# A change to a kernel

A Trainium2 kernel in raw Bass. Each change is traced through the code before it is run; then its result is given, and at the end why.

## The inputs

From the reference program:

~~~python
D_MODEL = 1024
BATCH = 1
SEQ = 1024
DEPTH = 2
GRID_W = 64
CTX_LEN = 256
D_MIX = 1024
HEAD_DIM = 64
EPS = 1e-6
A_GROUPS = 4
A_WIDTH = A_GROUPS * HEAD_DIM
CHUNK = 128
B_HEADS = 8
B_KV_HEADS = 2
B_GROUP = B_HEADS // B_KV_HEADS
B_WIDTH = B_HEADS * HEAD_DIM
B_KV_WIDTH = B_KV_HEADS * HEAD_DIM
Q_BLOCK = 128
ATTN_SCALE = HEAD_DIM ** -0.5
ROPE_THETA = 10000.0
HALF_ROT = HEAD_DIM // 2
ROPE_FREQS = HALF_ROT // 2
C_HEADS = 4
C_WIDTH = C_HEADS * HEAD_DIM
M_CHUNK = 128
F_BIAS_LO = 3.0
F_BIAS_HI = 6.0
SPLIT_SIZES = (A_WIDTH, A_WIDTH, A_WIDTH,
               B_WIDTH, B_KV_WIDTH, B_KV_WIDTH, B_WIDTH,
               C_WIDTH, C_WIDTH, C_WIDTH, C_WIDTH, C_WIDTH, 4 * C_HEADS)
D_IN = 3 * A_WIDTH + 2 * B_WIDTH + 2 * B_KV_WIDTH + 5 * C_WIDTH + 4 * C_HEADS
DEPTH_2 = 1
GLA_HEADS = 4
GLA_DK = 128
GLA_DV = 256
GLA_RANK = 16
GLA_TAU = 16.0
GLA_CHUNK = 64
GLA_QK = GLA_HEADS * GLA_DK
GLA_V = GLA_HEADS * GLA_DV
RET_HEADS = 4
RET_DK = 128
RET_DV = 256
def setup_inputs(seed=0):
    out = dict(first_inputs(seed))
    for name, value in second_inputs(seed + 1).items():
        if name != "x":
            out[name + "_2"] = value
    return out
def setup_inputs(seed=0):
    import zlib
    import numpy as np
    out = dict(_drawn_inputs(seed))
    spreads = {}
    factors = {'b_s': 8.0,
     'g_q': 8.0,
     'g_k': 8.0,
     'g_head': 5.52,
     'b_router_group_2': 3.547,
     'b_router_expert_2': 3.763}
    for name, (base, spread) in spreads.items():
        noise = np.random.default_rng([zlib.crc32(name.encode()), seed]).standard_normal(out[name].shape)
        drawn = base * np.exp(spread * noise) if base else spread * noise
        out[name] = __import__('jax').numpy.asarray(drawn.astype(out[name].dtype))
    for name, factor in factors.items():
        out[name] = (out[name] * factor).astype(out[name].dtype)
    return out
~~~

## The kernel

This version passes the check below. Parts that the changes do not touch are left out, as marked.

~~~python
from contextlib import ExitStack
import numpy as np
import concourse.bass as bass
from concourse import mybir
F32 = mybir.dt.float32
I32 = mybir.dt.int32
U32 = mybir.dt.uint32
ALU = mybir.AluOpType
ACT = mybir.ActivationFunctionType
AX = mybir.AxisListType.X
NC_T = 2
NL_T = 8
NT = NC_T + NL_T
T = NT * 128
# ... lines 15 to 26 left out
    def by(self, *key):
        self.n += self.step
        assert self.at.setdefault(key, self.n) == self.n, key
        return self.sem, self.step
    def of(self, *key):
        return self.sem, (self.at[key] if self.counted else self.at.get(key, 1))
# ... lines 33 to 39 left out
    def seq(self, e, ins):
        self.n += 1
        ins.then_inc(self.sem, 1)
        e.wait_ge(self.sem, self.n)
# ... lines 44 to 57 left out
def mm(e, out, pairs):
    n = len(pairs)
    for i, (l, r) in enumerate(pairs):
        ins = e.matmul(out, l, r, start=(i == 0), stop=(i == n - 1))
    return ins
def turn(e, pairs, idn):
    for o, i in pairs:
        ins = e.transpose(o, i, idn)
    return ins
def tile(t):
    return slice(t * 128, (t + 1) * 128)
# ... lines 69 to 72 left out
        self.arena, self.at = arena, 0
# ... lines 74 to 83 left out
def lockstep(units):
    units = list(units)
    while units:
        units = [u for u in units if next(u, units) is not units]
def staggered(units):
    before = None
    for u in units:
        for x in (u, before, u, before):
            if x is not None:
                next(x, None)
        before = u
    next(before, None)
    next(before, None)
def program(nc, I, out):
    with ExitStack() as ctx:
        arena = ctx.enter_context(nc.sbuf_tensor("arena", [128, ARENA], F32))
        psum = ctx.enter_context(nc.psum_tensor("psum", [128, 8, 512], F32))
# ... lines 101 to 106 stand in the diff
            s = Signal(ctx.enter_context(nc.semaphore(name)), step)
            every.append(s)
# ... lines 109 to 113 left out
        def landed(name):
            return signal(name, 16)
        P = [psum[:, i, :] for i in range(8)]
# ... lines 117 to 122 left out
        vo, ao, go = own("vector_step"), own("scalar_step"), own("gpsimd_step")
# ... lines 124 to 129 left out
        def all_met(e, stage):
            for n in met:
                e.wait_ge(*met[n].of(stage))
        al = Arena(arena)
        ident, ones, sel4, bsel, small = al(128), al(128), al(4, 128), al(128), al(64)
# ... lines 135 to 163 left out
        proj, turned, prod = signal("pe_projected"), signal("pe_turned"), signal("pe_multiplied")
        acop, aexp, arst = signal("a_copied"), signal("a_exponentials"), signal("a_rstd")
        vsta, vcop, vmul = signal("v_statistics"), signal("v_copied"), signal("v_products")
        gmul = signal("g_products")
        const_in, stage_in = landed("constants_landed"), landed("stage_constants_landed")
        rows_in = [landed(f"rows_landed{t}") for t in range(NT)]
        stored = [landed(f"rows_stored{i}") for i in range(2)]
        rope_in = [landed(f"rope_landed{i}") for i in range(2)]
        hn_out = [landed(f"hn_stored{i}") for i in range(NL_T)]
        xg_in = [landed(f"tokens_landed{i}") for i in range(3)]
        dn_in = [landed(f"down_landed{i}") for i in range(4)]
        yb_out = [landed(f"block_stored{i}") for i in range(3)]
# ... lines 176 to 181 stand in the diff
                             (gns[:, 2, :], I["norm_mix"]), (nf, I["norm_ffn"]), (badd[0], I["b_ada"][0]),
# ... lines 183 to 190 left out
        def v_setup(e):
            e.memset(ones, 1.0).then_inc(*vmul.by("ones"))
            e.memset(bsel, 0.0)
            e.memset(sel4, 0.0).then_inc(*vmul.by("sel"))
# ... lines 195 to 201 left out
        def a_setup(e):
            e.wait_ge(*const_ready())
            for i in range(2):
                if i:
                    e.wait_ge(*vmul.of("silu", 0))
                e.activation(ctmp, cvec[:, i], ACT.Exp, scale=-1.0).then_inc(*aexp.by("silu", i))
        def ada_src(n, g):
            return I["w_ada"][n][g] if n < 2 else I["w_ada2"][g]
        def g_pad(e, n, pad):
            go.seq(e, e.memset(pad, 0.0))
            e.wait_ge(*vmul.of("silu", 0 if n < 2 else 1))
            e.tensor_copy(pad[:, :, 0:2], cvec[:, 0 if n < 2 else 1]).then_inc(*gmul.by("pad", n))
        def pe_ada(e, n, g, pad, bank):
            w = weight(("ada", n, g), 512)
            e.wait_ge(*w_ready(("ada", n, g)))
            e.wait_ge(*gmul.of("pad", n))
# ... lines 218 to 222 left out
        def v_ada_row(e, n, g, mrow, bank):
# ... lines 224 to 226 left out
            e.tensor_copy(mrow, bank.rearrange("p (j c) -> p j c", j=4)).then_inc(*vcop.by("ada", n, g))
        def pe_ada_turn(e, n, g, mrow, bank):
            e.wait_ge(*vcop.of("ada", n, g))
# ... lines 230 to 237 left out
        al.at = top
        xnT, Y = al(8, T), al(NT, 1024)
        AM, gates_b = al(8, 2), al(16)
# ... lines 241 to 267 left out
        def v_am(e, l):
            X, xT, scale, M, ss, sq = norm_parts(l)
# ... lines 270 to 276 left out
        def a_norm(e, l):
            X, xT, scale, bias, ss, sq = norm_parts(l)
# ... lines 279 to 289 left out
            for t in range(NT):
                v = 1 if t < NC_T else 0
                e.wait_ge(*turned.of("norm", l, t, 0))
                for j in range(4):
                    ins = e.activation(xT[:, j, tile(t)], P[2 * (t % 4)][:, tile(j)], ACT.Identity,
                                       bias=bias[:, j, v:v + 1], scale=scale[:, j, v:v + 1])
                ins.then_inc(*acop.by("norm", l, t))
        def v_norm(e, l):
            X, xT, scale, bias, ss, sq = norm_parts(l)
            e.wait_ge(*arst.of("ss", l))
            e.tensor_scalar(ss, ss, 1.0 / 1024, 1e-6, ALU.mult, ALU.add).then_inc(*vsta.by("norm", l))
# ... lines 301 to 313 left out
        def g_norm(e, l):
            X, xT, scale, bias, ss, sq = norm_parts(l)
# ... lines 316 to 319 left out
        def pe_norm(e, l):
            X, xT, scale, bias, ss, sq = norm_parts(l)
# ... lines 322 to 328 left out
        al.at = keep
# ... lines 330 to 334 left out
        def gm_pair(l, p):
            return [t for t in (2 * p, 2 * p + 1) if t in tiles_of(l)]
# ... lines 337 to 372 left out
        def a_gm(e, l):
            for p in range(NT // 2 + 1):
                if p:
# ... lines 376 to 391 left out
                    for t in ts:
                        e.wait_ge(*vsta.of("gmzlog", l, t))
                        e.activation(t4a[:, t % 2, :], t4a[:, t % 2, :], ACT.Exp).then_inc(*aexp.by("gmzs", l, t))
                if p < NT // 2:
                    for t in (2 * p, 2 * p + 1):
                        e.wait_ge(*proj.of("gm1", l, t))
                        e.activation(KV[:, t, :], P[t % 2][:, 256:512], ACT.Copy).then_inc(*acop.by("kv", l, t))
                        if t in tiles_of(l):
# ... lines 400 to 405 left out
                            e.activation(vu[:, t % 4, :], P[2 + t % 2], ACT.Copy).then_inc(*acop.by("gmx", l, t))
# ... lines 407 to 465 left out
        def v_gm(e, l):
            for p in range(NT // 2):
                lockstep([v_gm_tile(e, l, t) for t in gm_pair(l, p)])
        al.at = keep
# ... lines 470 to 476 stand in the diff
            all_met(e, ("gm", l))
            e.dma_start(rope, I["k_rope1"]).then_inc(*stage_in.by("rope", l))
            e.dma_start(gqk[:, 0, :], I["g_q"][l].partition_broadcast(128)).then_inc(*stage_in.by("g_q", l))
            e.dma_start(gqk[:, 1, :], I["g_k"][l].partition_broadcast(128)).then_inc(*stage_in.by("qk", l))
            load_w(e, ("in", l, 5), I["w_in"][5][l], 512, proj.of("gm1", l, NT - 1))
        def qk_parts(t, kind):
            n = 2 if kind == "k" else 8
# ... lines 484 to 486 left out
        def qk_kinds(l, t):
            return ("k", "q") if t in tiles_of(l) else ("k",)
        def pe_qk(e, l):
            w = weight(("in", l, 2), 512)
            e.wait_ge(*w_ready(("in", l, 2)))
            def tail(t):
                yield
# ... lines 494 to 500 stand in the diff
                    e.wait_ge(*vmul.of("qk", l, t, "q"))
                    if t - 2 in tiles_of(l):
                        e.wait_ge(*acop.of("qT", l, t - 2))
                    turn(e, [(P[4 + t % 2][:, tile(j)], qs[:, t % 4, tile(j)]) for j in range(4)], ident
# ... lines 505 to 516 left out
        def a_qk(e, l):
            def norm(t, kind):
                n, x_, y_, z_, st = qk_parts(t, kind)
                e.wait_ge(*vsta.of("qk", l, t, kind))
                ao.seq(e, e.activation(st, st, ACT.Ln))
                e.activation(st, st, ACT.Exp, scale=-0.5).then_inc(*arst.by("qk", l, t, kind))
            for p in range(NT // 2 + 1):
                ts, before = (2 * p, 2 * p + 1), (2 * p - 2, 2 * p - 1)
                if p < NT // 2:
                    for t in ts:
                        if t in tiles_of(l):
# ... lines 528 to 530 left out
                            e.activation(qs[:, t % 4, :], P[t % 2], ACT.Copy).then_inc(*acop.by("q", l, t))
                if p:
                    for t in before:
                        e.wait_ge(*turned.of("k", l, t))
                        e.activation(kT[:, :, tile(t)], P[2 + t % 2][:, 0:256].rearrange("p (g t) -> p g t", g=2),
                                     ACT.Copy).then_inc(*acop.by("kT", l, t))
                    for t in before:
                        if t in tiles_of(l):
                            e.wait_ge(*turned.of("q", l, t))
# ... lines 540 to 558 stand in the diff
                    x5 = x_.rearrange("p (h r s f) -> p h r s f", h=n, r=2, s=2)
                    z5 = z_.rearrange("p (h r s f) -> p h r s f", h=n, r=2, s=2)
                    s5 = rope[:, t - NC_T, 64:128].rearrange("p (r s f) -> p r s f", r=2, s=2)
                    e.wait_ge(*vsta.of("qkn", l, t, kind))
                    e.wait_ge(*stage_in.of("qk", l))
                    for r in range(2):
                        for s in range(2):
# ... lines 566 to 574 stand in the diff
                n, x_, y_, z_, st = qk_parts(t, kind)
                x3 = x_.rearrange("p (h d) -> p h d", h=n)
                y3 = y_.rearrange("p (h d) -> p h d", h=n)
                e.wait_ge(*gmul.of("sq", l, t, kind))
                m = vo.did(e.tensor_reduce(st, y3, AX, ALU.add))
                yield
                e.wait_ge(*m)
                e.tensor_scalar(st, st, 1.0 / 64, 1e-6, ALU.mult, ALU.add).then_inc(*vsta.by("qk", l, t, kind))
                yield
                e.wait_ge(*arst.of("qk", l, t, kind))
                m = vo.did(e.tensor_tensor(x3, x3, bc(st, 64), ALU.mult))
                yield
                e.wait_ge(*m)
                ins = e.tensor_tensor(x3, x3, mid(gqk[:, 0 if kind == "q" else 1, :], n), ALU.mult)
                if t >= NC_T:
                    ins.then_inc(*vsta.by("qkn", l, t, kind))
                    yield
                    e.wait_ge(*vsta.of("qkn", l, t, kind))
                    m = vo.did(e.tensor_tensor(y3, x3, mid(rope[:, t - NC_T, 0:64], n), ALU.mult))
                    yield
                    e.wait_ge(*m)
                    e.wait_ge(*gmul.of("rot", l, t, kind))
                    ins = e.tensor_tensor(x_, y_, z_, ALU.add)
                ins.then_inc(*vmul.by("qk", l, t, kind))
# ... lines 599 to 615 stand in the diff
            e.wait_ge(*w_ready(("in", l, 5)))
            for t in gm_pair(l, p):
                for n, w in ((0, w3), (1, w5)):
                    if t - 1 in tiles_of(l):
                        e.wait_ge(*vmul.of("gate", l, t - 1, n))
                    mm(e, P[6 + n], [(xnT[:, k, tile(t)], w[:, k, :]) for k in range(8)]
                       ).then_inc(*proj.by("gate", l, t, n))
        def a_gate(e, l, p):
            for t in gm_pair(l, p):
                t1, t2 = t1g[:, t % 2, :], t2g[:, t % 2, :]
                for n, x, x1 in ((0, t1, t1), (1, t2, t2[:, 0:256])):
                    e.wait_ge(*proj.of("gate", l, t, n))
                    if t - 2 in tiles_of(l):
                        e.wait_ge(*vmul.of("gate", l, t - 2, n))
# ... lines 630 to 635 stand in the diff
                e.wait_ge(*aexp.of("gate", l, t, 0))
                v_logsig(e, t1, P[6], t1).then_inc(*vsta.by("gatelog", l, t, 0))
                e.wait_ge(*aexp.of("gates", l, t, 0))
                e.tensor_tensor(Y[:, t, 256:768], P[6], t1, ALU.mult).then_inc(*vmul.by("gate", l, t, 0))
                e.wait_ge(*aexp.of("gate", l, t, 1))
                vo.seq(e, v_logsig(e, t2, P[7], t2))
                e.tensor_tensor(t2[:, 0:256], t2[:, 0:256], t2[:, 256:512], ALU.add).then_inc(*vsta.by("gatelog", l, t, 1))
# ... lines 643 to 648 stand in the diff
        mrow1 = KV[:, 0:4, 0:128]
# ... lines 650 to 678 left out
        def pe_att(e, l):
            units = att_units(l)
# ... lines 681 to 684 left out
            def turn_P(u, g):
                take(g % 2)
                n = att_tiles(l, u) * 128
                turn(e, [(P[5 + g % 2][:, tile(2 * j + r)], Pm[:, u % 2, r * n + (2 * g + j) * 128:r * n + (2 * g + j + 1) * 128])
                         for j in range(2) for r in range(2)], ident).then_inc(*turned.by("P", l, u, g))
                bank_free[g % 2] = copied_P(l, u, g)
            def turn_values(u):
                e.wait_ge(*acop.of("values", l, u))
                take(1)
                turn(e, [(P[6][:, 0:128], Of[:, u % 2, :])], ident).then_inc(*turned.by("values", l, u))
                bank_free[1] = vmul.of("att", l, u)
            for u in range(len(units) + 2):
                if u < len(units):
# ... lines 698 to 701 left out
                    for r, a_, b_ in score_parts(l, u):
                        if (r, a_, n) == (1, 0, T):
                            e.wait_ge(*prod.of("scores", l, u, 0, T))
                        ins = e.matmul(att_scores(l, u, r)[:, a_:b_], qT[64 * r:64 * r + 64, h // 2, tile(t)],
                                       kT[64 * r:64 * r + 64, h // 4, a_:b_], start=True, stop=True)
                        if (r, b_) in ((0, T), (0, n - 256), (1, 256)) or n < T:
                            ins.then_inc(*prod.by("scores", l, u, r, b_))
# ... lines 709 to 741 left out
        def v_att(e, l):
            units = att_units(l)
            for u in range(len(units) + 2):
# ... lines 745 to 759 left out
                if 0 < u <= len(units):
                    for g in range(3, att_tiles(l, u - 1) // 2):
                        e.wait_ge(*turned.of("P", l, u - 1, g))
                        e.tensor_copy(PT[:, half(g)], P[5 + g % 2]).then_inc(*vcop.by("PT", l, u - 1, g))
# ... lines 764 to 778 left out
        def a_att(e, l):
            units = att_units(l)
            for u in range(len(units) + 1):
                if u:
                    for g in range(min(3, att_tiles(l, u - 1) // 2)):
                        e.wait_ge(*turned.of("P", l, u - 1, g))
                        e.activation(PT[:, half(g)], P[5 + g % 2], ACT.Copy).then_inc(*acop.by("PT", l, u - 1, g))
                if u < len(units):
                    n, st = att_tiles(l, u) * 128, sts[:, u % 4, :]
                    if u > 1:
                        e.wait_ge(*turned.of("P", l, u - 2, att_tiles(l, u - 2) // 2 - 1))
                    for r in range(2):
                        e.wait_ge(*vsta.of("att", l, u, r))
                        e.activation(Pm[:, u % 2, r * n:(r + 1) * n], att_scores(l, u, r), ACT.Exp, bias=st[:, 2 + r:3 + r],
                                     scale=0.125, accum_out=st[:, 4 + r:5 + r]).then_inc(*aexp.by("att", l, u, r))
                if u:
# ... lines 795 to 798 left out
                    e.activation(Of[:, v % 2, :], P[7][:, 0:128], ACT.Copy).then_inc(*acop.by("values", l, v))
        al.at = keep
        kc, va, qkT = al(NT, 256), al(NT, 4, 65), al(4, T)
        graw, gcol, LILF = al(2, 256), al(2, 2, 64), al(2, T)
# ... lines 803 to 819 stand in the diff
            e.wait_ge(*w_ready(("in", l, 4)))
            e.wait_ge(*w_ready(("in", l, 6)))
# ... lines 822 to 870 stand in the diff
            return l < DEPTH - 1 or c >= NC_T
        def rows4(d):
            return slice(32 * d, 32 * d + 4)
# ... lines 874 to 907 stand in the diff
                to, frm, m3 = by_chunk(stack[r, :]), by_chunk(NM[r, :]), by_chunk(M[r, :])
# ... lines 909 to 916 left out
                ins = e.tensor_tensor(by_chunk(stack[64 + 32 * d:68 + 32 * d, :]), by_chunk(Wd[r, :]),
                                      bc(frm[:, :, 0 if d else 127], 128), ALU.add)
            ins.then_inc(*vsta.by("stack", l))
            e.wait_ge(*vsta.of("stack", l))
            for d in range(2):
                r = rows4(d)
                ends = by_chunk(stack[r, :])[:, :, 0 if d else 127]
                ins = e.tensor_tensor(dx[r], bc(ends, 4), mid(ident[r, 32 * d:32 * d + 4], NT), ALU.mult)
            ins.then_inc(*vsta.by("ends", l))
# ... lines 926 to 935 stand in the diff
                e.activation(colA[:, c0:c0 + n], P[c0 // 4][:, 0:n * 128].rearrange("p (c g x) -> p c g x", c=n, g=4)[:, :, :, 0:4],
                             ACT.Exp)
# ... lines 938 to 940 left out
            for d in range(2):
                e.activation(colM[:, :, d, :], m3[:, :, 32 * d:32 * d + 4], ACT.Exp, scale=-1.0)
# ... lines 943 to 947 left out
        def pe_gates(e, l):
            e.wait_ge(*vsta.of("nm", l))
# ... lines 950 to 953 left out
            e.wait_ge(*vsta.of("stack", l))
# ... lines 955 to 966 left out
        def g_gates(e, l):
            e.memset(stack, 0.0).then_inc(*gmul.by("stack", l))
# ... lines 969 to 971 left out
        def g_keys(e, l, d, n):
            c = scan_order(d)[n]
            if n < NT - 1:
                e.tensor_tensor(kw[:, d, n % 2, :].rearrange("p (h n) -> p h n", h=4),
                                kc[:, c, :].rearrange("p (h n) -> p h n", h=4), bc(colA[:, c, 2 + d, :], 64), ALU.mult
                                ).then_inc(*gmul.by("kw", l, d, n))
        def second(d, n):
            m = scan_order(1 - d).index(scan_order(d)[n])
            return m if m < n else None
        def step_of(l, d, n):
            c = scan_order(d)[n]
# ... lines 983 to 996 stand in the diff
                for j in range(2):
                    for r in range(2):
                        p = 64 * r
                        e.matmul(pr[r][:, tile(j)], qkT[p:p + 64, 2 + j, cs], qkT[p:p + 64, j, cs], start=True, stop=True)
# ... lines 1001 to 1021 left out
            if n < NT - 1:
                kw3 = kw[:, d, n % 2, :].rearrange("p (h n) -> p h n", h=4)
                e.wait_ge(*gmul.of("kw", l, d, n))
                for h in range(4):
                    p, j = 64 * (h % 2), h // 2
                    ins = e.matmul(pO[p:p + 64, 260 + j * 65:325 + j * 65], kw3[:, h, :], va[:, c, h, :], start=True, stop=True)
            ins.then_inc(*prod.by("out", l, d, n))
            yield
# ... lines 1030 to 1047 stand in the diff
                    ins = e.tensor_tensor(n4[:, :, r, :], pr[r][:, 256:386].rearrange("p (j n) -> p j n", j=2), bc(g2, 65), ALU.mult)
                ins.then_inc(*vmul.by("inter", l, d, n))
            yield
            if full:
                e.wait_ge(*aexp.of("arg", l, d, n))
                for r in range(2):
                    D4 = Dm[:, d, :].rearrange("p (j r t) -> p j r t", j=2, r=2)[:, :, r, :]
# ... lines 1055 to 1066 left out
            if full:
                e.wait_ge(*vmul.of("inter", l, d, n))
                e.tensor_tensor(nd[:, d, :], pO[:, 0:260], nd[:, d, :], ALU.add).then_inc(*vmul.by("num", l, d, n))
# ... lines 1070 to 1082 left out
            if full and second(d, n) is not None:
                e.wait_ge(*gmul.of("sq", l, d, n))
                vo.seq(e, e.tensor_reduce(s_[:, 4:8], sqb[:, d, :].rearrange("p (h n) -> p h n", h=4), AX, ALU.add))
                e.tensor_scalar(s_[:, 4:8], s_[:, 4:8], 1.0 / 64, 1e-6, ALU.mult, ALU.add).then_inc(*vsta.by("hn", l, d, n))
        def a_step(e, l, d, n):
            c, cs, full, full1 = step_of(l, d, n)
            if full:
                e.wait_ge(*vsta.of("arg", l, d, n))
                for h in range(4):
                    ins = e.activation(Dm[:, d, tile(h)], Dm[:, d, tile(h)], ACT.Exp, bias=colW[:, c, d, h:h + 1])
                ins.then_inc(*aexp.by("arg", l, d, n))
# ... lines 1094 to 1097 left out
            if full and second(d, n) is not None:
# ... lines 1099 to 1101 left out
                e.activation(s_, s_, ACT.Exp, scale=-0.5).then_inc(*arst.by("hn", l, d, n))
        def g_step(e, l, d, n):
            c, cs, full, full1 = step_of(l, d, n)
# ... lines 1105 to 1111 left out
            if full and second(d, n) is not None:
# ... lines 1113 to 1115 left out
                e.tensor_tensor(sqb[:, d, :], HF[:, c, :], HF[:, c, :], ALU.mult).then_inc(*gmul.by("sq", l, d, n))
            yield
            if full and second(d, n) is not None:
# ... lines 1119 to 1121 left out
                e.wait_ge(*stage_in.of("g_head", l))
                go.seq(e, e.tensor_tensor(HF[:, c, :], HF[:, c, :], gh, ALU.mult))
                e.tensor_tensor(Y[:, c, 768:1024], HF[:, c, :], Y[:, c, 768:1024], ALU.mult).then_inc(*gmul.by("y", l, d, n))
# ... lines 1125 to 1132 left out
        al.at = top
        yT = al(8, T)
        al.at = keep
# ... lines 1136 to 1249 left out
        al.at = top
# ... lines 1251 to 1254 left out
        al.at = work
# ... lines 1256 to 1268 left out
        al.at = work
# ... lines 1270 to 1335 left out
        def a_gla_in(e, h):
            e.wait_ge(*stage_in.of("wlr", h))
            for d, b_ in ((0, bf), (1, bb)):
                for n, (a0, a1) in enumerate(COLS3):
                    e.wait_ge(*proj.of("z", h, d, n))
                    e.activation(b_[:, a0:a1], P[3 * d + n][:, 0:a1 - a0], ACT.Identity,
                                 bias=bz[:, 4 * d + h:4 * d + h + 1]).then_inc(*acop.by("z", h, d, n))
# ... lines 1343 to 1375 left out
        def gla_sums(d):
            b_ = bb if d else bf
# ... lines 1378 to 1524 left out
        def pe_gla_out(e, h, c):
            hf, cc, i = (c - NC_T) // 4, (c - NC_T) % 4, c % 2
            yield
            b, cs = P[3 + i][:, 0:256], tile(cc)
# ... lines 1529 to 1645 left out
        al.at = ret_work
# ... lines 1647 to 1694 left out
        al.at = ret_work
# ... lines 1696 to 1938 left out
        al.at = ret_work
# ... lines 1940 to 2021 left out
        def a_hn(e):
            for t in range(NL_T):
                e.wait_ge(*turned.of("hn", t, 0))
                for j in range(4):
                    ins = e.activation(OT[:, j, tile(t)], P[2 * (t % 4)][:, tile(j)], ACT.Identity,
                                       bias=MOD2[:, 24 + j, 0:1], scale=AF[:, j:j + 1])
# ... lines 2028 to 2036 left out
        al.at = ret_work
# ... lines 2038 to 2237 left out
        def a_turn(e, n):
# ... lines 2239 to 2241 left out
            for j in range(4):
                ins = e.activation(xb[n % 2][:, j, :], P[0][:, tile(j)], ACT.Identity, bias=MOD2[:, 24 + j, 0:1],
                                   scale=AF[:, j:j + 1])
# ... lines 2245 to 2314 left out
        al.at = ret_work
# ... lines 2316 to 2541 left out
def second_inputs(r, x):
# ... lines 2543 to 2549 left out
    part = [np.arange(o[i], o[i + 1]) for i in range(12)]
    gq, gk, gv, gg, lf, lb, rq, rk, rv, rg, mg, mr = part
# ... lines 2552 to 2578 left out
def _constants():
# ... lines 2580 to 2592 left out
    r["k_mneg"] = np.tile(neg, (1, 1, 4))
    rst = np.ones((128, T), np.float32)
# ... lines 2595 to 2619 left out
    lf, lb = np.log1p(-np.exp2(-5.0 - h)), np.log1p(-np.exp2(-5.5 - h))
# ... lines 2621 to 2698 left out
~~~

## The check

Each version is built for the chip and then run in the instruction-level simulator with its race detector on. The run must end, and the outputs must be finite and agree with the reference within bounds. A version can fail by a data race, a semaphore race, a deadlock, NaN or inf, wrong values, a read of memory that it has not written, or a refusal by the build. The simulator fills memory that was never written with NaN and refuses most reads of bytes that still belong to an earlier tile.

## Change 1, to the kernel above

~~~diff
--- before.py
+++ after.py
@@ -101,6 +101,7 @@
         X1 = nc.dram_tensor("x1_scratch", [T, 1024], F32, kind="Internal").ap()
         X2 = nc.dram_tensor("x2_scratch", [1024, 1024], F32, kind="Internal").ap()
         HN = nc.dram_tensor("hn_scratch", [1024, 1024], F32, kind="Internal").ap()
+        NMD = nc.dram_tensor("gate_rows_scratch", [8, T], F32, kind="Internal").ap()
         YB = nc.dram_tensor("yb_scratch", [NB * 128, 1024], F32, kind="Internal").ap()
         every = []
         def signal(name, step=1):
@@ -176,6 +177,8 @@
         y1_in = [landed(f"first_rows_landed{i}") for i in range(NL_T)]
         y2_in = [landed(f"second_rows_landed{i}") for i in range(3)]
         fin_out = landed("output_stored")
+        nm_out = landed("gate_rows_stored")
+        nm_in = [landed(f"gate_rows_landed{i}") for i in range(4)]
         def sp_setup(e):
             for dst, src in ((ident, I["k_ident"]),
                              (gns[:, 0, :], I["g_norm"][0]), (gns[:, 1, :], I["g_norm"][1]),
@@ -470,7 +473,7 @@
         KV, kT, qT = al(NT, 256), al(2, T), al(4, T)
         mark = al.at
         rope, gqk = al(NL_T, 128), al(2, 64)
-        qs, t1b, t2b, kds, stb = al(4, 512), al(2, 512), al(2, 512), al(2, 2, 128), al(2, 16)
+        qs, t1b, t2b, kds, stb = al(4, 512), al(2, 512), al(2, 512), al(4, 2, 128), al(2, 16)
         t1g, t2g = al(2, 512), al(2, 512)
         def sp_qk(e, l):
             load_w(e, ("in", l, 3), I["w_in"][3][l], 512, proj.of("gm0", l, NT - 1))
@@ -494,7 +497,7 @@
                 e.wait_ge(*vcop.of("kdup", l, t))
                 if t - 2 >= 0:
                     e.wait_ge(*acop.of("kT", l, t - 2))
-                turn(e, [(P[2 + t % 2][:, tile(g)], kds[:, t % 2, g, :]) for g in range(2)], ident
+                turn(e, [(P[2 + t % 2][:, tile(g)], kds[:, t % 4, g, :]) for g in range(2)], ident
                      ).then_inc(*turned.by("k", l, t))
                 yield
                 if t in tiles_of(l):
@@ -540,19 +543,24 @@
                             e.activation(qT[:, :, tile(t)], P[4 + t % 2].rearrange("p (g t) -> p g t", g=4), ACT.Copy
                                          ).then_inc(*acop.by("qT", l, t))
                 if p < NT // 2:
-                    for kind in ("k", "q"):
+                    if p == 0:
                         for t in ts:
-                            if kind in qk_kinds(l, t):
-                                norm(t, kind)
-                    a_gate(e, l, p)
+                            norm(t, "k")
+                    for t in gm_pair(l, p):
+                        norm(t, "q")
+                    units = a_gate(e, l, p)
+                    next(units, None)
+                    if p + 1 < NT // 2:
+                        for t in (2 * p + 2, 2 * p + 3):
+                            norm(t, "k")
+                    next(units, None)
         def g_qk(e, l):
             def part(t, kind):
                 n, x_, y_, z_, st = qk_parts(t, kind)
                 if kind == "q":
-                    e.wait_ge(*vmul.of("qk", l, t, "k"))
                     e.wait_ge(*acop.of("q", l, t))
-                elif t >= 2:
-                    e.wait_ge(*vmul.of("qk", l, t - 2, qk_kinds(l, t - 2)[-1]))
+                if t >= 2 or kind == "q":
+                    e.wait_ge(*(vmul.of("qk", l, t, "k") if kind == "q" else vmul.of("qk", l, t - 2, qk_kinds(l, t - 2)[-1])))
                 e.tensor_tensor(y_, x_, x_, ALU.mult).then_inc(*gmul.by("sq", l, t, kind))
                 yield
                 if t >= NC_T:
@@ -566,9 +574,11 @@
                             ins = e.tensor_tensor(z5[:, :, r, s, :], x5[:, :, r, 1 - s, :], mid(s5[:, r, s, :], n), ALU.mult)
                     ins.then_inc(*gmul.by("rot", l, t, kind))
                 yield
+            lockstep([part(t, "k") for t in (0, 1)])
             for p in range(NT // 2):
-                for kind in ("k", "q"):
-                    lockstep([part(t, kind) for t in (2 * p, 2 * p + 1) if kind in qk_kinds(l, t)])
+                lockstep([part(t, "q") for t in gm_pair(l, p)])
+                if p + 1 < NT // 2:
+                    lockstep([part(t, "k") for t in (2 * p + 2, 2 * p + 3)])
         def v_qk(e, l):
             e.wait_ge(*stage_in.of("qk", l))
             def part(t, kind):
@@ -599,17 +609,21 @@
                 yield
                 if kind == "k":
                     k3 = KV[:, t, 0:128].rearrange("p (g d) -> p g d", g=2)
-                    kd4 = kds[:, t % 2].rearrange("p g (r d) -> p g r d", r=2)
+                    kd4 = kds[:, t % 4].rearrange("p g (r d) -> p g r d", r=2)
                     e.wait_ge(*vmul.of("qk", l, t, "k"))
-                    if t >= 2:
-                        e.wait_ge(*turned.of("k", l, t - 2))
+                    if t >= 4:
+                        e.wait_ge(*turned.of("k", l, t - 4))
                     e.tensor_copy(kd4[:, :, 0, :], k3)
                     e.tensor_copy(kd4[:, :, 1, :], k3).then_inc(*vcop.by("kdup", l, t))
                     yield
+            lockstep([part(t, "k") for t in (0, 1)])
             for p in range(NT // 2):
-                for kind in ("k", "q"):
-                    lockstep([part(t, kind) for t in (2 * p, 2 * p + 1) if kind in qk_kinds(l, t)])
-                v_gate(e, l, p)
+                lockstep([part(t, "q") for t in gm_pair(l, p)])
+                units = v_gate(e, l, p)
+                next(units, None)
+                if p + 1 < NT // 2:
+                    lockstep([part(t, "k") for t in (2 * p + 2, 2 * p + 3)])
+                next(units, None)
         def pe_gate(e, l, p):
             w3, w5 = weight(("in", l, 3), 512), weight(("in", l, 5), 512)
             e.wait_ge(*w_ready(("in", l, 3)))
@@ -630,6 +644,7 @@
                     a_log1p(e, x, P[6 + n]).then_inc(*aexp.by("gate", l, t, n))
                     e.wait_ge(*vsta.of("gatelog", l, t, n))
                     e.activation(x1, x1, ACT.Exp).then_inc(*aexp.by("gates", l, t, n))
+                yield
         def v_gate(e, l, p):
             for t in gm_pair(l, p):
                 t1, t2 = t1g[:, t % 2, :], t2g[:, t % 2, :]
@@ -643,6 +658,7 @@
                 e.wait_ge(*aexp.of("gates", l, t, 1))
                 e.tensor_tensor(Y[:, t, 768:1024], P[7][:, 256:512], t2[:, 0:256], ALU.mult
                                 ).then_inc(*vmul.by("gate", l, t, 1))
+                yield
         al.at = mark
         Pm, PT, sts = al(2, 2 * T), al(2 * T), al(4, 8)
         Of, pad1 = al(2, 128), al(8, 32)
@@ -803,17 +819,17 @@
         LI, LF = LILF[0:36, 0, :], LILF[0:36, 1, :]
         C0, kw, nd, colW, gh = al(2, 2, 130), al(2, 2, 256), al(2, 260), al(NT, 2, 4), al(256)
         colA, colM, dec1, dx, scst = al(NT, 4, 4), al(NT, 2, 4), al(2, NT, 2), al(NT, 4), al(2, 8)
-        gb = gates_b[0:36]
+        gb, B_, M_ = gates_b[0:36], al(T), al(T)
         al.at = top
-        B_, M_, stack, rst, HF = al(T), al(T), al(T), al(T), al(NT, 256)
+        stack, HF, NMb = al(T), al(NT, 256), al(2, 2, 512)
         mneg, Dm, sqb = al(2, 512), al(2, 512), al(2, 256)
         assert al.at <= top + 8 * T
         B, M, NM, Wd = B_[0:36, :], M_[0:36, :], B_[0:36, :], LI
         def sp_ml(e, l):
             e.wait_ge(*vmul.of("gb", l))
+            e.dma_start(gh, I["g_head"][l].partition_broadcast(128)).then_inc(*stage_in.by("g_head", l))
             for d in range(2):
                 e.dma_start(gb[32 * d:32 * d + 4, 1 - d:5 - d], I["b_gates"][l]).then_inc(*stage_in.by("b_gates", l, d))
-            e.dma_start(gh, I["g_head"][l].partition_broadcast(128)).then_inc(*stage_in.by("g_head", l))
             load_w(e, ("out", l, 1), I["w_out"][l][1], 512, proj.of("ml4", l, NT - 1))
         def pe_ml(e, l):
             w4, w6 = weight(("in", l, 4), 512), weight(("in", l, 6), 272)
@@ -822,49 +838,112 @@
             for t in range(NT):
                 i = t % 2
                 if t >= 2:
-                    e.wait_ge(*vcop.of("mlv", l, t - 2))
-                mm(e, P[i], [(xnT[:, k, tile(t)], w4[:, k, :]) for k in range(8)]).then_inc(*proj.by("ml4", l, t))
-                if t >= 2:
                     e.wait_ge(*acop.of("mlg", l, t - 2))
                 mm(e, P[2 + i][:, 0:272], [(xnT[:, k, tile(t)], w6[:, k, :]) for k in range(8)]
                    ).then_inc(*proj.by("ml6", l, t))
-                e.wait_ge(*acop.of("mlg", l, t))
-                if t >= 2:
-                    e.wait_ge(*vcop.of("mlqk", l, t - 2))
-                turn(e, [(P[4 + i][:, tile(j)], graw[:, i, tile(j)]) for j in range(2)] +
-                     [(P[4 + i][:, tile(2 + j)], kc[:, t, tile(j)]) for j in range(2)], ident
-                     ).then_inc(*turned.by("mlqk", l, t))
-                if t >= 2:
-                    e.wait_ge(*acop.of("mlif", l, t - 2))
-                turn(e, [(P[6 + i][0:64, tile(j)], gcol[:, i, j, :]) for j in range(2)], ident
-                     ).then_inc(*turned.by("mlif", l, t))
-        def a_ml(e, l):
+                if t:
+                    pe_ml_gates(e, l, t - 1)
             for t in range(NT):
                 i = t % 2
+                if t >= 2:
+                    e.wait_ge(*vcop.of("mlv", l, t - 2))
+                mm(e, P[i], [(xnT[:, k, tile(t)], w4[:, k, :]) for k in range(8)]).then_inc(*proj.by("ml4", l, t))
+                if t:
+                    pe_ml_keys(e, l, t - 1)
+                else:
+                    pe_ml_gates(e, l, NT - 1)
+            pe_ml_keys(e, l, NT - 1)
+        def pe_ml_gates(e, l, t):
+            i = t % 2
+            e.wait_ge(*acop.of("mlg", l, t))
+            if t >= 2:
+                e.wait_ge(*vcop.of("mlq", l, t - 2))
+                e.wait_ge(*acop.of("mlif", l, t - 2))
+            turn(e, [(P[6 + i][0:64, tile(j)], gcol[:, i, j, :]) for j in range(2)], ident
+                 ).then_inc(*turned.by("mlif", l, t))
+            turn(e, [(P[4 + i][:, tile(j)], graw[:, i, tile(j)]) for j in range(2)], ident
+                 ).then_inc(*turned.by("mlq", l, t))
+        def pe_ml_keys(e, l, t):
+            i = t % 2
+            e.wait_ge(*acop.of("mlk", l, t))
+            if t >= 2:
+                e.wait_ge(*vcop.of("mlkT", l, t - 2))
+            else:
+                e.wait_ge(*vcop.of("mlq", l, NT - 2 + t))
+            turn(e, [(P[4 + i][:, tile(j)], kc[:, t, tile(j)]) for j in range(2)], ident).then_inc(*turned.by("mlk", l, t))
+        def a_ml(e, l):
+            for t in range(NT + 1):
+                if t < NT:
+                    i = t % 2
+                    e.wait_ge(*proj.of("ml6", l, t))
+                    if t >= 2:
+                        e.wait_ge(*turned.of("mlq", l, t - 2))
+                    else:
+                        e.wait_ge(*gmul.of("gcol", l))
+                    e.activation(gcol[:, i].rearrange("p g (d x) -> p g d x", d=2)[:, :, :, 0:4],
+                                 P[2 + i][:, 256:272].rearrange("p (g d h) -> p g d h", g=2, d=2), ACT.Copy)
+                    e.activation(graw[:, i, :], P[2 + i][:, 0:256], ACT.Copy).then_inc(*acop.by("mlg", l, t))
+                if t:
+                    u = t - 1
+                    e.wait_ge(*turned.of("mlif", l, u))
+                    e.activation(LILF[0:64, :, tile(u)], P[6 + u % 2][0:64, 0:256].rearrange("p (g t) -> p g t", g=2), ACT.Copy
+                                 ).then_inc(*acop.by("mlif", l, u))
+            for t in range(NT):
                 e.wait_ge(*proj.of("ml4", l, t))
-                e.activation(kc[:, t, :], P[i][:, 0:256], ACT.Copy, scale=0.125).then_inc(*acop.by("mlk", l, t))
-                e.wait_ge(*proj.of("ml6", l, t))
-                if t >= 2:
-                    e.wait_ge(*turned.of("mlif", l, t - 2))
-                else:
-                    e.wait_ge(*gmul.of("gcol", l))
-                e.activation(gcol[:, i].rearrange("p g (d x) -> p g d x", d=2)[:, :, :, 0:4],
-                             P[2 + i][:, 256:272].rearrange("p (g d h) -> p g d h", g=2, d=2), ACT.Copy)
-                e.activation(graw[:, i, :], P[2 + i][:, 0:256], ACT.Copy).then_inc(*acop.by("mlg", l, t))
-                e.wait_ge(*turned.of("mlif", l, t))
-                e.activation(LILF[0:64, :, tile(t)], P[6 + i][0:64, 0:256].rearrange("p (g t) -> p g t", g=2), ACT.Copy
-                             ).then_inc(*acop.by("mlif", l, t))
+                e.activation(kc[:, t, :], P[t % 2][:, 0:256], ACT.Copy, scale=0.125).then_inc(*acop.by("mlk", l, t))
+                if t == 0:
+                    e.wait_ge(*vsta.of("lf", l))
+                    ao.seq(e, e.activation(B, LF, ACT.Abs))
+                    ao.seq(e, e.activation(B, B, ACT.Exp, scale=-1.0))
+                    e.activation(B, B, ACT.Ln, bias=1.0).then_inc(*aexp.by("soft", l))
         def v_ml(e, l):
             e.memset(gates_b, 0.0).then_inc(*vmul.by("gb", l))
             e.memset(va[:, :, :, 64:65], 1.0)
             for t in range(NT):
-                i = t % 2
+                e.wait_ge(*turned.of("mlq", l, t))
+                e.tensor_copy(qkT[:, 0:2, tile(t)], P[4 + t % 2][:, 0:256].rearrange("p (g t) -> p g t", g=2)
+                              ).then_inc(*vcop.by("mlq", l, t))
+            rows_ = v_gate_rows(e, l)
+            next(rows_)
+            for t in range(NT):
                 e.wait_ge(*acop.of("mlk", l, t))
-                e.tensor_copy(va[:, t, :, 0:64], P[i][:, 256:512].rearrange("p (h d) -> p h d", h=4)
+                e.tensor_copy(va[:, t, :, 0:64], P[t % 2][:, 256:512].rearrange("p (h d) -> p h d", h=4)
                               ).then_inc(*vcop.by("mlv", l, t))
-                e.wait_ge(*turned.of("mlqk", l, t))
-                e.tensor_copy(qkT[:, :, tile(t)], P[4 + i].rearrange("p (g t) -> p g t", g=4)
-                              ).then_inc(*vcop.by("mlqk", l, t))
+                e.wait_ge(*turned.of("mlk", l, t))
+                e.tensor_copy(qkT[:, 2:4, tile(t)], P[4 + t % 2][:, 0:256].rearrange("p (g t) -> p g t", g=2)
+                              ).then_inc(*vcop.by("mlkT", l, t))
+                next(rows_, None)
+            for _ in rows_:
+                pass
+        def v_gate_rows(e, l):
+            e.wait_ge(*acop.of("mlif", l, NT - 1))
+            e.wait_ge(*stage_in.of("b_gates", l, 1))
+            e.tensor_scalar(LF, LF, gb[:, 3:4], None, ALU.add).then_inc(*vsta.by("lf", l))
+            vo.seq(e, e.tensor_scalar(LI, LI, gb[:, 1:2], None, ALU.add))
+            yield
+            e.wait_ge(*aexp.of("soft", l))
+            vo.seq(e, e.scalar_tensor_tensor(LF, LF, 0.0, B, ALU.min, ALU.subtract))
+            yield
+            for d in range(2):
+                r = rows4(d)
+                def view(ap, a_, b_):
+                    return ap[r, b_ - 1:a_ - 1 if a_ else None:-1] if d else ap[r, a_:b_]
+                for c in range(NT):
+                    ins = e.tensor_tensor_scan(view(B_, 128 * c, 128 * c + 128), ones[r, 0:128],
+                                               view(LILF[:, 1, :], 128 * c, 128 * c + 128), 0.0, ALU.mult, ALU.add)
+                    if c == NT // 2 - 1:
+                        yield
+                vo.seq(e, ins)
+                yield
+                init = 0.0
+                for a_, b_ in ((0, NC_T * 128), (NC_T * 128, T)):
+                    vo.seq(e, e.tensor_tensor_scan(view(M_, a_, b_), view(LILF[:, 1, :], a_, b_), view(LILF[:, 0, :], a_, b_),
+                                                   init, ALU.add, ALU.max))
+                    init = M_[r, a_:a_ + 1] if d else M_[r, b_ - 1:b_]
+                yield
+            vo.seq(e, e.tensor_tensor(Wd, LI, B, ALU.subtract))
+            e.tensor_tensor(NM, B, M, ALU.subtract).then_inc(*vsta.by("nm", l))
+            e.wait_ge(*vsta.of("nm", l))
         def scan_order(d):
             return list(range(NT)) if d == 0 else list(range(NC_T))[::-1] + list(range(NC_T, NT))[::-1]
         def emits(l, c):
@@ -874,34 +953,28 @@
         def by_chunk(ap):
             return ap.rearrange("p (c t) -> p c t", c=NT)
         def sp_gates(e, l):
+            all_met(e, ("ml", l))
             if l == 0:
                 e.wait_ge(*vmul.of("sel"))
                 for d in range(2):
                     e.dma_start(sel4[rows4(d)], I["k_sel4"]).then_inc(*stage_in.by("sel4", d))
                     e.dma_start(bsel[rows4(d)], I["k_bsel"]).then_inc(*stage_in.by("bsel", d))
-            all_met(e, ("ml", l))
             e.dma_start(mneg[:, 0, :], I["k_mneg"][0]).then_inc(*stage_in.by("mneg0", l))
-            e.dma_start(mneg[:, 1, :], I["k_mneg"][1]).then_inc(*stage_in.by("mneg1", l))
-            e.dma_start(rst[0:36, :], I["k_rst"][0:36, :]).then_inc(*stage_in.by("gates", l))
+            e.dma_start(mneg[:, 1, :], I["k_mneg"][1]).then_inc(*stage_in.by("gates", l))
+            e.wait_ge(*vsta.of("nm", l))
+            for d in range(2):
+                e.dma_start(NMD[4 * d:4 * d + 4, :], NM[rows4(d), :]).then_inc(*nm_out.by(l, d))
+            e.wait_ge(*nm_out.of(l, 1))
+            for n in range(NT):
+                for d in range(2):
+                    c = scan_order(d)[n]
+                    if emits(l, c):
+                        if n >= 2 and emits(l, scan_order(d)[n - 2]):
+                            e.wait_ge(*vsta.of("arg", l, d, n - 2))
+                        e.dma_start(NMb[:, d, n % 2, :].rearrange("p (h t) -> p h t", h=4),
+                                    NMD[4 * d:4 * d + 4, tile(c)].partition_broadcast(128)
+                                    ).then_inc(*nm_in[2 * d + n % 2].by(l, d, n))
         def v_gates(e, l):
-            e.wait_ge(*stage_in.of("gates", l))
-            e.tensor_scalar(LF, LF, gb[:, 3:4], None, ALU.add).then_inc(*vsta.by("lf", l))
-            vo.seq(e, e.tensor_scalar(LI, LI, gb[:, 1:2], None, ALU.add))
-            e.wait_ge(*aexp.of("soft", l))
-            vo.seq(e, e.scalar_tensor_tensor(LF, LF, 0.0, B, ALU.min, ALU.subtract))
-            for d in range(2):
-                r = rows4(d)
-                def view(ap, a_, b_):
-                    return ap[r, b_ - 1:a_ - 1 if a_ else None:-1] if d else ap[r, a_:b_]
-                vo.seq(e, e.tensor_tensor_scan(view(B_, 0, T), rst[r, :], view(LILF[:, 1, :], 0, T), 0.0, ALU.mult, ALU.add))
-                init = 0.0
-                for a_, b_ in ((0, NC_T * 128), (NC_T * 128, T)):
-                    vo.seq(e, e.tensor_tensor_scan(view(M_, a_, b_), view(LILF[:, 1, :], a_, b_), view(LILF[:, 0, :], a_, b_),
-                                                   init, ALU.add, ALU.max))
-                    init = M_[r, a_:a_ + 1] if d else M_[r, b_ - 1:b_]
-            vo.seq(e, e.tensor_tensor(Wd, LI, B, ALU.subtract))
-            e.tensor_tensor(NM, B, M, ALU.subtract).then_inc(*vsta.by("nm", l))
-            e.wait_ge(*vsta.of("nm", l))
             e.wait_ge(*gmul.of("stack", l))
             for d in range(2):
                 r = rows4(d)
@@ -926,10 +999,6 @@
             e.memset(C0, 0.0).then_inc(*vmul.by("state", l, 2))
             e.wait_ge(*vmul.of("state", l, 2))
         def a_gates(e, l):
-            e.wait_ge(*vsta.of("lf", l))
-            ao.seq(e, e.activation(B, LF, ACT.Abs))
-            ao.seq(e, e.activation(B, B, ACT.Exp, scale=-1.0))
-            e.activation(B, B, ACT.Ln, bias=1.0).then_inc(*aexp.by("soft", l))
             for c0 in range(0, NT, 4):
                 n = min(4, NT - c0)
                 e.wait_ge(*turned.of("cols", l, c0))
@@ -983,14 +1052,9 @@
             return c, tile(c), emits(l, c), n > 0 and emits(l, scan_order(d)[n - 1])
         def pe_step(e, l, d, n):
             c, cs, full, full1 = step_of(l, d, n)
-            r4, (pA, p0, p1, pO) = rows4(d), P[4 * d:4 * d + 4]
+            p0, p1, pO = P[4 * d:4 * d + 3]
             pr = (p0, p1)
             if full:
-                if full1:
-                    e.wait_ge(*vsta.of("arg", l, d, n - 1))
-                for h in range(4):
-                    ins = e.matmul(pA[:, tile(h)], sel4[r4, h, :], NM[r4, cs], start=True, stop=True)
-                ins.then_inc(*prod.by("arg", l, d, n))
                 if full1:
                     for r in range(2):
                         e.wait_ge(*vmul.of("weighted", l, d, n - 1, r))
@@ -1030,18 +1094,19 @@
             yield
         def v_step(e, l, d, n):
             c, cs, full, full1 = step_of(l, d, n)
-            pA, p0, p1, pO = P[4 * d:4 * d + 4]
+            p0, p1, pO = P[4 * d:4 * d + 3]
             pr, s_ = (p0, p1), scst[:, d, :]
             n3 = nd[:, d, :].rearrange("p (h n) -> p h n", h=4)
             n4 = nd[:, d, :].rearrange("p (j r n) -> p j r n", j=2, r=2)
             H3 = HF[:, c, :].rearrange("p (h n) -> p h n", h=4)
             if full:
-                e.wait_ge(*prod.of("arg", l, d, n))
+                e.wait_ge(*nm_in[2 * d + n % 2].of(l, d, n))
+                e.wait_ge(*stage_in.of("gates", l))
                 if full1:
                     e.wait_ge(*prod.of("out", l, d, n - 1))
                 if n == 0 or not full1:
                     e.wait_ge(*aexp.of("cols", l))
-                e.tensor_tensor(Dm[:, d, :], pA, mneg[:, d, :], ALU.add).then_inc(*vsta.by("arg", l, d, n))
+                e.tensor_tensor(Dm[:, d, :], NMb[:, d, n % 2, :], mneg[:, d, :], ALU.add).then_inc(*vsta.by("arg", l, d, n))
                 for r in range(2):
                     g2 = colA[:, c, d, :].rearrange("p (j r) -> p j r", r=2)[:, :, r]
                     e.wait_ge(*prod.of("sc", l, d, n, 1))
~~~

### Trace

1. Hunks in order.
- DRAM scratch `NMD` [8, T] is added.
- Semaphores `nm_out` and `nm_in[0..3]` are added.
- `kds` grows from 2 to 4 slots, in `pe_qk` and `v_qk`.
- The K parts of pair p+1 move between the two gate tiles of pair p, on Scalar and Vector. `a_gate` and `v_gate` become generators.
- `B_`, `M_` move from `top` to the `keep` region. `rst` goes and `NMb` (2,2,512) comes.
- `sp_ml` loads `gh` first.
- `pe_ml`, `a_ml`, `v_ml` become two passes, with `v_gate_rows` inside `v_ml`.
- `sp_gates` puts `all_met` first, drops `rst`, stores NM to DRAM and loads broadcast rows.
- `v_gates` loses its head, including `e.wait_ge(*stage_in.of("gates", l))`.
- `pe_step` loses the `sel4` matmul. The banks become `P[4*d:4*d+3]`.
- `v_step` reads `NMb` and waits on `nm_in` and "gates".

2. kds. Is a slot overwritten early? Tile 4 takes slot 0 and waits `turned.of("k", l, t - 4)`, that is tile 0. Tiles 0 to 3 have their own slots. Tile 9 takes slot 1 and waits for tile 5. Closed.

3. QK order. Can it lock? At p=0 Vector does k(0,1), q(0,1), gate 0, k(2,3), gate 1, and Scalar norms in the same order. GpSimd's k(2) waits `vmul.of("qk", l, 0, "q")`, already issued by Vector. At l=1, p=0 `gm_pair` is taken as empty, as `emits` suggests; both generators end at once, and k(2) waits on k(0). At p=4 no next pair exists. The two `next` calls run the two tiles; nothing follows the second yield. `pe_qk`'s interleaving is partly left out, but the K turn needed at pair p is two pairs old. No cycle shows.

4. `pe_ml` pass one. ml6(0), ml6(1), gates(0), ml6(2) after mlg(0), and so on; gates(9) comes after ml4(0). Banks are 2/3 for ml6, 6/7 for mlif, 4/5 for mlq. Scalar rewrites `gcol[:, i]` only after `turned.of("mlq", l, t - 2)`, which the PE issues after the mlif turn. gates(2) waits mlq(0) and mlif(0). Closed.

5. Pass two. keys(0) goes to bank 4 after `vcop.of("mlq", l, 8)`, keys(1) to bank 5 after mlq(9); keys(2) waits mlkT(0). Scalar copies mlk(0), then waits "lf". Vector issues "lf" after all ten mlq copies, which do not need pass two beyond ml4(0). Vector then reads mlk(0), and mlk(0) precedes "soft" on Scalar. No deadlock.

6. Gate rows. Ten scans of 128 with `ones[r, 0:128]` and start 0.0 replace one scan with a reset mask. For d=1, c=0 the slice is `127:None:-1`; for c=9 it is `1279:1151:-1`. Inputs share quadrant 0 or quadrant 1, and the `vo.seq` after the last scan holds the next reader. The M scan reads LILF, not B. Values agree.

7. `M` junk rows. `NM = B - M` reads partitions 0 to 35, while the scans write 0 to 3 and 32 to 35. Are rows 4 to 31 of `M_` written? Keep offsets in floats: the buffers up to `scst` end at 16344, so `M_` is 17624 to 18904. `t2g` covers 17568 to 18592 on all partitions. The last 312 floats lie past the QK and attention buffers. Earlier stages at `keep` (lines 241 to 267 and 330 to 334) are left out, so whether those bytes were written by layer 0 is undecided. It stays a risk of NaN.

8. Space at `top`: 1280+2560+2048+1024+1024+512 = 8448, under 10240. The arena total cannot be formed.

9. DRAM rows. `nm_out` takes two DMAs and SP waits for 32, the full count, at l=0; 64 at l=1. On `nm_in[0]`, n=2 is issued after `vsta.of("arg", l, 0, 0)`, and Vector issues that after row 0 has landed. So one DMA is in flight per semaphore, as the Trainium skill's DMA page asks (one semaphore per in-flight slot). The same wait frees the `NMb` slot. At l=1 n=0,1 do not emit and n=2 skips the wait; the layer-0 readers are behind `all_met`. Closed.

10. `stage_in` counts. `gh` and the two `b_gates` DMAs share it, and Vector waits for the last. The next increments come after `all_met(("ml", l))`, so nothing later can fill that count. GpSimd's "g_head" wait comes after everything has landed. Closed.

11. Banks in `pe_step`. p0 is now `P[0]`, formerly `pA`, so the first write still lands in `P[0]`. The set touched is a subset of the old one; the ordering against `a_gates` is in left-out lines, but `P[0]` loses no printed wait on the PE's first trip. `full1` trips wait "weighted". `Dm` waits `prod.of("out", l, d, n - 1)`.

12. The removed wait. The old `v_gates` began with `stage_in.of("gates", l)`, so "nm", "stack" and "ends" all came after the landing of sel4, bsel, mneg and rst. Who waits now? mneg is covered in `v_step`. `sel4` has lost its printed reader.
`bsel` is still loaded: `e.dma_start(bsel[rows4(d)], I["k_bsel"])` at l=0, and now issued after `all_met`, hence after Vector has met "ml".
`pe_gates` opens with `vsta.of("nm", l)` and later `vsta.of("stack", l)`. Vector reaches both without any "gates" wait, since `v_gate_rows` waits mlif, b_gates and soft, and `v_gates` starts at `gmul.of("stack", l)`.

13. Does the PE read `bsel` there? `dx` is built from the chunk ends and a diagonal of `ident`, on `rows4(d)`, the rows `bsel` is filled on. Spreading it over partitions for `dec1` needs a selector operand, and `bsel` has no other printed user. The matmul's lines (955 to 966) are left out, and so is any wait of their own. On the printed lines, the DMA into `bsel` and a PE read after "ends" have lost their only ordering. The skill's DMA page gives the completion semaphore as the only ordering; issue time does not help.

14. Weighing. The pipelining of QK, the two-pass ml and the row broadcast all hold. Two faults remain. The first is the unordered `bsel` load in layer 0, which follows from a removed wait with no replacement on the PE's path. The second is a NaN from the tail of `M_`, which depends on left-out allocations. The first has better support from printed lines, so a data race is the forecast, with a pass if `pe_gates` holds a wait of its own.

Verdict before the run: it fails with a data race (chance of passing: 36 in 100).

### Result

The version read memory that it had not written, or went out of bounds.

~~~text
RuntimeError: Attempt to read data for sbuf tensor arena (id: 6) accessed memory that's partially uninitialized
~~~

## Trying a fix

Step 7 found it: `NM = B - M` reads rows 4 to 31 of `M_`, now up to float 18904 in `arena`, likely the "partially uninitialized" bytes. The scans cannot fill them, so a memset must. The "gates" wait lost at step 12 is restored too.

~~~diff
--- before.py
+++ after.py
@@ -899,4 +899,5 @@
         def v_ml(e, l):
             e.memset(gates_b, 0.0).then_inc(*vmul.by("gb", l))
+            vo.seq(e, e.memset(M_, 0.0))
             e.memset(va[:, :, :, 64:65], 1.0)
             for t in range(NT):
@@ -976,4 +977,5 @@
                                     ).then_inc(*nm_in[2 * d + n % 2].by(l, d, n))
         def v_gates(e, l):
+            e.wait_ge(*stage_in.of("gates", l))
             e.wait_ge(*gmul.of("stack", l))
             for d in range(2):
~~~

The memset covers every row and column of `M_` before the scans, and `vo.seq` orders it. The restored wait puts "stack" and "ends" behind the `bsel` load; SP issues that load without waiting for `v_gates`, so no cycle forms. The remaining risk is "nm", now signalled inside `v_ml` before the last two copies out of banks 0, 1, 4 and 5: a left-out PE write could race with them. A pass is somewhat likelier than not. Chance of passing: 70 in 100.

The patched version passed the check.

The run confirms that filling `M_` together with the restored "gates" wait lets the version pass; it was not run on a chip. The memset cures the read, filling 128 rows where 36 are read. "A memset must" is too strong: subtracting on `rows4(d)` alone also avoids this read, though whether a left-out line reads rows 4 to 31 of `M_` or `NM` is not shown. The try also speaks of "the last two copies" after "nm"; four remain, two each for tiles 8 and 9. Float 18904 counts from `keep`, not the start of `arena`. The restored wait was not run alone, and its need rests on left-out `pe_gates` lines.

## Why change 1 failed

The rule is the check's: no read by a Vector operation of memory that the kernel has not written, even in rows whose values are not used. In the kernel before the change `M_` stood at `top` + 1280 to 2560, the j = 1 part of `xnT`, which `a_norm` (likely with `xT` = `xnT`) writes on all 128 partitions. That old data satisfied the check. `B` needs no such cover, because `e.activation(B, LF, ACT.Abs)` fills all 36 rows.

Chip harm is unclear. The printed users of `NM` take only the eight live rows, so leftovers there would be ignored and on those lines the memset changes no value that is used; but if a `pe_gates` product spans all 36 rows, a leftover NaN could spread. Not run.

The trace in hindsight. Step 7 found the place, with the right arithmetic, and left it "undecided"; step 14 then ranked it below the `bsel` load. Whether an earlier tenant had written those bytes does rest on left-out lines, but the printed code already showed a 36-row read with an eight-row writer, and protection by `xnT` that the move took away, which called for more weight.

The order was also overlooked. `NM` is computed before `vsta.by("nm", l)`, and "stack" and "ends" come after that, so the unwritten read is met before the PE could use `bsel` behind "ends". "NaN" was the wrong class as well: the check refuses the read itself.

The second fault, steps 12 and 13, cannot occur behind "ends" in the patched version: `e.wait_ge(*stage_in.of("gates", l))` again opens `v_gates`. Whether the failing version would also have raced was not run.

Step 11 speaks only of `P[0]`; for d = 1 the first bank is `P[4]`.

To carry over. When a buffer moves in the arena, compare the partitions each operand reads with those its own writers fill; rows that were covered only by an earlier tenant lose that cover, unless something has written every byte of them at the new offset.
